# A change to a kernel

A Trainium2 kernel in raw Bass. Each change is traced through the code before it is run; then its result is given, and at the end why.

## The inputs

From the reference program:

~~~python
D_MODEL = 1024
BATCH = 1
SEQ = 512
DEPTH = 1
D_MIX = D_MODEL
D_LRU = D_MIX // 2
D_CONV = D_MIX - D_LRU
LRU_HEADS = 8
LRU_HEAD_DIM = D_LRU // LRU_HEADS
LRU_CONV_WIDTH = 4
LRU_C = 8.0
LRU_A_MIN = 0.9
LRU_A_MAX = 0.999
CONV_GROUPS = 8
CONV_GROUP_DIM = D_CONV // CONV_GROUPS
CONF_KERNEL = 31
PEER_HEADS = 8
PEER_N_KEYS = 128
PEER_N_EXPERTS = PEER_N_KEYS ** 2
PEER_D_QUERY = 256
PEER_HALF = PEER_D_QUERY // 2
PEER_TOPK = 16
PEER_BLOCK = 128
EPS = 1e-6
DEPTH_2 = 2
N_A_LAYERS = (DEPTH_2 + 1) // 2
N_B_LAYERS = DEPTH_2 - N_A_LAYERS
HEAD_DIM = 64
N_HEADS = D_MODEL // HEAD_DIM
N_KV = 4
GQA_R = N_HEADS // N_KV
KV_DIM = N_KV * HEAD_DIM
NUM_BUCKETS = 32
MAX_DISTANCE = 2048
CMP_BLOCK = 32
CMP_STRIDE = 16
CMP_HIDDEN = 256
SEL_BLOCK = 64
SEL_TOPN = 8
SEL_Q_CHUNK = 16
FORCE_BONUS = 100.0
WIN = 256
BAND_BLOCK = 128
DILATIONS = ((128, 1), (512, 4), (2048, 16))
N_DIL = len(DILATIONS)
FFN_HIDDEN = -(-8 * D_MODEL // (3 * 256)) * 256
RMS_EPS = 1e-6
def setup_inputs(seed=0):
    out = dict(first_inputs(seed))
    for name, value in second_inputs(seed + 1).items():
        if name != "x":
            out[name + "_2"] = value
    return out
def setup_inputs(seed=0):
    import zlib
    import numpy as np
    out = dict(_drawn_inputs(seed))
    spreads = {}
    factors = {'lru_b_rg': 6.112,
     'lru_b_ig': 5.395,
     'beta_lru': 2.999,
     'beta_conv': 2.772,
     'a_b_gate_2': 3.275,
     'a_pe_k_2': 8.0,
     'kv_norm_2': 4.103}
    for name, (base, spread) in spreads.items():
        noise = np.random.default_rng([zlib.crc32(name.encode()), seed]).standard_normal(out[name].shape)
        drawn = base * np.exp(spread * noise) if base else spread * noise
        out[name] = __import__('jax').numpy.asarray(drawn.astype(out[name].dtype))
    for name, factor in factors.items():
        out[name] = (out[name] * factor).astype(out[name].dtype)
    return out
~~~

## The kernel

This version passes the check below. Parts that the changes do not touch are left out, as marked.

~~~python
from contextlib import ExitStack
import numpy as np
import concourse.bass as bass
from concourse import mybir
P = 128
ALU = mybir.AluOpType
ACT = mybir.ActivationFunctionType
F32 = mybir.dt.float32
F32R = mybir.dt.float32r
I32 = mybir.dt.int32
U32 = mybir.dt.uint32
AX_X = mybir.AxisListType.X
T = 512
TT = T // P
D = 1024
DK = D // P
# ... lines 17 to 20 left out
PH, NKEY, TOPK = 8, 128, 16
SLOTS = PH * TOPK
HP = 2 * PH
NH, DH, NKV = 16, 64, 4
GR = NH // NKV
FK = 2816 // P
NBUCKET = 32
NCMP = (T - 32) // 16 + 1
CMP_POS = 32
# ... lines 30 to 46 left out
VEC = {}
_at = 0
for _name, _n in (("mix_g", DK), ("lru_w", LRU_TAPS * LK), ("lru_b", LK), ("b_rg", 2 * LK), ("b_ig", 2 * LK),
                  ("lam", 2 * LK), ("conf_w", CONF_TAPS * LK), ("conf_b", LK), ("conf_g", LK), ("conf_nb", LK),
                  ("beta_lru", LK), ("beta_conv", LK), ("ffn_g", DK), ("fin1_g", DK), ("a_mix_g", DK),
                  ("b_mix_g", DK), ("a_ffn_g", DK), ("b_ffn_g", DK), ("kv_g", DK), ("fin2_g", DK)):
    VEC[_name] = _at
# ... lines 54 to 60 stand in the diff
_u = _o = 0
for _name, _n, _k in STREAM:
    FIRST_UNIT[_name], FIRST_TILE[_name] = _u, _o
    _u += _n
    _o += _n // 2 if _k == 11 else _n
ARENA = 32000
# ... lines 67 to 80 stand in the diff
class Steps:
    def __init__(self, eng, sem):
        self.eng, self.sem, self.base, self.k = eng, sem, 0, 0
    def do(self, ins):
        ins.then_inc(self.sem, 1)
# ... lines 86 to 94 left out
        self.s, self.start, self.end, self.per = steps, start, end, per
    def __enter__(self):
        self.before = self.s.base, self.s.k
# ... lines 98 to 105 left out
def program(nc, t):
    with ExitStack() as ctx:
        def sb(name, shape, dtype=F32):
            return ctx.enter_context(nc.sbuf_tensor(name, shape, dtype))
        def sem(name):
            return ctx.enter_context(nc.semaphore(name))
        ps = ctx.enter_context(nc.psum_tensor("ps", [P, 8, 512], F32))
# ... lines 113 to 116 left out
        sq = sb("sq", [P, DK, T])
        rstd = sb("rstd", [P, T])
        std = sb("std", [P, T])
        ring = sb("ring", [P, RING, 11 * P])
        vec = sb("vec", [P, NVEC])
        consts = sb("consts", [P, NCONST])
        held = sb("held", [P, 7])
        in_gain, first_gain2 = sb("in_gain", [P, DK]), sb("first_gain2", [P, DK])
# ... lines 125 to 129 left out
        arena = sb("arena", [P, ARENA])
        rows_dram = nc.dram_tensor("bias_rows", (NH, ROWLEN), F32).ap()
        ident = consts[:, 0:P]
# ... lines 133 to 136 left out
        eps = consts[:, 4 * P + TOPK:4 * P + TOPK + 1]
        flip = consts[:, 4 * P + TOPK + 1:5 * P + TOPK + 1]
        center = consts[:, 5 * P + TOPK + 1:]
        class Region:
            def __init__(self, at=0):
                self.at = at
            def take(self, *shape):
                size = int(np.prod(shape))
                ap = arena[:, self.at:self.at + size]
                self.at += size
                assert self.at <= ARENA, self.at
                names = "abcd"[:len(shape)]
                if len(shape) > 1:
                    ap = ap.rearrange(f"p ({' '.join(names)}) -> p {' '.join(names)}",
                                      **dict(zip(names[:-1], shape[:-1])))
                return ap
# ... lines 153 to 160 left out
        def bank(b):
            return ps[:, b, :]
# ... lines 163 to 179 left out
        low = e.take(4, 2 * D)
        qT = low[:, 3, :].rearrange("p (a b) -> p a b", b=T)
        q_first = low[:, 3, :].rearrange("p (a b) -> p a b", b=P)
        skT = e.take(HP, NKEY)
# ... lines 184 to 204 left out
        proj = a.take(20, T)
        vtok = a.take(2, TT, 256)
        hg = a.take(2, 2, 2, 2 * NCMP)
# ... lines 208 to 233 stand in the diff
        n_hi, n_lo = rounded("n_hi", n_at, DK, T), rounded("n_lo", sq_at, DK, T)
        at = [arena_at + 4 * f.at + 4 * x for x in (0, FK * T)] + [arena_at + 4 * (ARENA - 11 * P * x) for x in (4, 2)]
# ... lines 236 to 255 left out
        w_landed = [sem(f"w_landed{j}") for j in range(RING)]
        unit_done = sem("unit_done")
        tile_drained = sem("tile_drained")
        split_hi, split_lo = sem("split_hi"), sem("split_lo")
        n_split_hi, n_split_lo = sem("n_split_hi"), sem("n_split_lo")
        square_ready, square_added, mean_done, root_done = (sem(x) for x in (
            "square_ready", "square_added", "mean_done", "root_done"))
# ... lines 263 to 269 stand in the diff
        sigb_ready, glu_ready, xc_ready = sem("sigb_ready"), sem("glu_ready"), sem("xc_ready")
        gates_ready, gates_read, a_ready, w_ready, root_ready = (sem(x) for x in (
# ... lines 272 to 284 left out
        def stream(pe, name, rhs):
            _, units, kt = next(s for s in STREAM if s[0] == name)
# ... lines 287 to 304 left out
        def split_rests(pool, name):
            _, units, kt = next(s for s in STREAM if s[0] == name)
            with pool.Fori(0, units // RING) as i:
                for j in range(RING):
                    pool.wait_ge(split_hi, split_units[name] + RING * i + j + 1)
                    pool.tensor_tensor(w_lo[:, j % 2, 0:kt * P], ring[:, j, 0:kt * P], w_hi[:, j % 2, 0:kt * P],
                                       ALU.subtract).then_inc(split_lo, 1)
        def act_stage(act, name, feed=(), first=None, drain=None, unroll=False):
            _, units, kt = next(s for s in STREAM if s[0] == name)
            u0, rounds = FIRST_UNIT[name], units // RING
            def hi(i, no):
                j = no % RING
                act.wait_ge(w_landed[j], 16 * (u0 // RING + 1 + i + no // RING))
                act.wait_ge(unit_done, u0 + RING * i + no - 1)
                act.copy(w_hi[:, j % 2, 0:kt * P], ring[:, j, 0:kt * P]).then_inc(split_hi, 1)
            def body(i, drain, last=False):
                for j in range(RING):
                    if not last or j + 2 < RING:
                        hi(i, j + 2)
                    if drain:
                        drain(i, j)
            for x in range(2):
                if feed:
                    feed[x]()
                hi(0, x)
            if feed:
                feed[2]()
            body(0, first)
            if unroll:
                for i in range(1, rounds - 1):
                    body(i, drain)
            else:
# ... lines 337 to 343 stand in the diff
        def split_high(act, name, k):
            act.activation(n_hi[:, k, :], hs[k], ACT.Copy, scale=GAIN[name][:, k:k + 1]).then_inc(n_split_hi, 1)
        def split_low(dve, name, k):
            dve.wait_ge(n_split_hi, split_tiles[name] + k + 1)
            dve.scalar_tensor_tensor(out=n_lo[:, k, :], in0=hs[k], scalar=GAIN[name][:, k:k + 1], in1=n_hi[:, k, :],
                                     op0=ALU.mult, op1=ALU.subtract).then_inc(n_split_lo, 1)
# ... lines 350 to 376 left out
        def split_unit(pe, name, i, j, hi, lo, first=None, read=None):
            _, units, kt = next(s for s in STREAM if s[0] == name)
            o0, c0, two = FIRST_TILE[name], split_units[name], kt == 11
            if two and j % 2 == 0:
                pe.wait_ge(tile_drained, o0 + 2 * i + j // 2 - 1)
            elif not two:
                wait_tile(pe, o0 + RING * i + j)
            pe.wait_ge(split_lo, c0 + RING * i + j + 1)
            passes = [(k, w, r) for k in range(kt) for w, r in ((w_hi, hi), (w_hi, lo), (w_lo, hi))]
            if first:
                passes = ([(k, w, hi) for k in range(kt) for w in (w_hi, w_lo)] + [(k, w_hi, lo) for k in range(kt)])
            for no, (k, w, r) in enumerate(passes):
                x, cols = k + kt * (j % 2) if two else k, slice(k * P, (k + 1) * P)
                if first and w is w_hi:
                    pe.wait_ge(n_split_hi if r is hi else n_split_lo, split_tiles[first] + k + 1)
                mm = pe.matmul(bank(j // 2 if two else j), w[:, j % 2, cols], r[:, x, :],
                               start=no == 0 and not (two and j % 2),
                               stop=no == len(passes) - 1 and not (two and not j % 2))
                if read and no % 3 == 2 and k < kt - 1:
                    mm.then_inc(read, 1)
            mm.then_inc(unit_done, 1)
        def stream_split(pe, name, hi, lo, start=0, end=None):
            _, units, kt = next(s for s in STREAM if s[0] == name)
            with pe.Fori(start, units // RING if end is None else end) as i:
                for j in range(RING):
                    split_unit(pe, name, i, j, hi, lo)
        def unit_full(eng, name, i, j):
            eng.wait_ge(unit_done, FIRST_UNIT[name] + RING * i + j + 1)
        def add_residual(dve, name, ks=range(DK)):
# ... lines 406 to 427 left out
        ex_ready, ex_done, ids_ready = (sem(x) for x in ("ex_ready", "ex_done", "ids_ready"))
        uv_landed = [sem(f"uv_landed{p}") for p in range(ALL_PAIRS)]
        dots_ready, gel_ready, diag_ready, uv_used = (sem(x) for x in ("dots_ready", "gel_ready", "diag_ready", "uv_used"))
        acc_ready = sem("acc_ready")
        acc_turned, peer_added = sem("acc_turned"), sem("peer_added")
# ... lines 433 to 440 stand in the diff
        REST_FROM, REST_TO = 5, 63
        QUERY_STEPS = HP * DK
        def query_steps(no):
            if not REST_FROM <= no < REST_TO:
# ... lines 445 to 450 stand in the diff
        ALL_SCORES = PH + 2 * PH
        def place_of(no):
# ... lines 453 to 464 stand in the diff
                if x == 0:
                    pe.wait_ge(tile_drained, QO - 1 if hd < 2 else QO + 2 * (hd - 1))
                pe.wait_ge(w_landed[u % RING], 16 * ((QU + u) // RING + 1))
                for k in range(DK):
                    if u == 0:
                        pe.wait_ge(ffn_ready, k + 1)
                    mm = pe.matmul(ps[:, 2 + hd % 2, P * x:P * x + P], ring[:, u % RING, k * P:(k + 1) * P], n[:, k, 0:P],
# ... lines 472 to 539 left out
            def turn_sum(tt):
                for q in range(2):
# ... lines 542 to 544 left out
                    for j in range(4):
                        tr = pe.transpose(ps[:, 5 + q, P * j:P * j + P], acc[q][:, P * j:P * j + P], ident)
                    tr.then_inc(acc_turned, 1)
            def bias_row(c):
                if c == 0:
                    pe.wait_ge(rel_in, 16)
                    pe.wait_ge(rel_neg, 1)
                pe.wait_ge(onehot_in, 16 * (c // 4 + 1))
# ... lines 553 to 560 stand in the diff
                    bias_row(BIAS_AT.index(no))
                if no < HP - 2 * HEADS_FIRST:
# ... lines 563 to 565 left out
                for step in query_steps(no):
                    rest_query(*divmod(step, DK))
# ... lines 568 to 578 stand in the diff
                act.wait_ge(peer_added, 2 * (TT - 1))
            if k >= 2:
                act.wait_ge(square_added, x - 3)
            dst = sums_a[:, 2 + which if k else which, 0:EARLY]
            if which:
                act.activation(dst, h[:, k, 0:EARLY], ACT.Square, scale=col("fin1_g", k)).then_inc(square_ready, 1)
# ... lines 585 to 595 left out
        def peer_act(act):
# ... lines 597 to 643 left out
            def gelu(no):
# ... lines 645 to 647 left out
                act.activation(gel[:, p, :], dots[:, p, :], ACT.Gelu_apprx_tanh,
                               scale=tok_scale[:, tt:tt + 1]).then_inc(gel_ready, 1)
            def keep_row(c):
                act.wait_ge(row_ready, c + 1)
# ... lines 652 to 658 stand in the diff
                    size = min(HALF_ROWS, ROWLEN - HALF_ROWS * x)
                    act.dma_start(rows_dram[:, HALF_ROWS * x:HALF_ROWS * x + size],
                                  rowbuf[0:NH, 0:size]).then_inc(rows_stored, 16)
            def keep_sum(tt):
                for q in range(2):
                    act.wait_ge(uv_used, TILE_GROUPS * (tt + 1))
# ... lines 665 to 670 stand in the diff
                if no in (4, 6):
                    keep_first_scores(HEADS_FIRST + no // 2 - 2)
# ... lines 673 to 677 left out
                    keep_rest_scores(REST_SCORES[no - 1])
                if hd + 2 < TT * ROUNDS and g == 4:
# ... lines 680 to 685 stand in the diff
                    keep_row(BIAS_AT.index(no - 1))
            keep_sum(TT - 1)
        def retrieve(dve, step, tt, i):
            dve.wait_ge(scores_drained, i + 1 if tt == 0 else PH + 2 * (i + 1))
# ... lines 690 to 770 left out
        def peer_dve(dve, step):
# ... lines 772 to 777 left out
            def add_sum(tt):
                for q in range(2):
                    dve.wait_ge(acc_turned, 2 * tt + q + 1)
                    part = h[:, 4 * q:4 * q + 4, P * tt:P * tt + P]
                    dve.tensor_tensor(part, ps[:, 5 + q, :].rearrange("p (a b) -> p a b", a=4), part,
                                      ALU.add).then_inc(peer_added, 1)
            for no in range(ALL_GROUPS):
                tt, hd, g = no // TILE_GROUPS, no // GROUPS, no % GROUPS
                dot_products(dve, no)
                if hd + 2 < TT * ROUNDS:
                    if g == 0:
                        parts = retrieve(dve, step, *divmod(hd + 2, ROUNDS))
                    next(parts)
# ... lines 791 to 797 stand in the diff
            early_add(dve, 2 * DK - 1)
            add_sum(TT - 1)
        def peer_pool(pool):
            pool.wait_ge(ylru_ready, LK)
            pool.dma_start(skT, t["sub_keys"]).then_inc(sk_in, 16)
            def gather(no):
# ... lines 804 to 809 left out
                if no % GROUPS == 0:
                    pool.wait_ge(ids_ready, no // GROUPS + 1)
                for r in range(PAIR):
                    pool.indirect_dma_start(uvrow[p][r], None, t["peer_uv"],
                                            bass.IndirectOffsetOnAxis(ap=expert_id[:, tt, slot + r:slot + r + 1], axis=0)
# ... lines 815 to 828 stand in the diff
            for j in range(RING):
                split_unit(pe, f"{l}_up", 0, j, n_hi, n_lo, first=None if j else f"{l}_ffn")
# ... lines 831 to 833 left out
            pe.wait_ge(tile_drained, FIRST_TILE[f"{l}_up"] + 2 * FK)
# ... lines 835 to 1136 left out
        def attn_tables(sp, L):
# ... lines 1138 to 1140 left out
            for it in range(8):
# ... lines 1142 to 1144 left out
                if L is LA:
                    sp.dma_start(tabA[:, x, :, 0:512], toeplitz(head, "sel", 512)).then_inc(L.tab_in[x], 16)
                    sp.dma_start(tabA[:, x, :, 512:896], toeplitz(head, "win", 384)).then_inc(L.tab_in[x], 16)
                else:
                    sp.dma_start(tabB0[x], toeplitz(head, "dil0", 256)).then_inc(L.tab_in[x], 16)
                    sp.dma_start(tabB[:, x, :, 0:512], toeplitz(head, "dil1", 512)).then_inc(L.tab_in[x], 16)
                    sp.dma_start(tabB[:, x, :, 512:1024], toeplitz(head, "dil2", 512)).then_inc(L.tab_in[x], 16)
        wg_in, w1_in, w2_in, pe_in, tcmp_in = (sem(x) for x in ("wg_in", "w1_in", "w2_in", "pe_in", "tcmp_in"))
        gl_ready, gl_biased, gate_ready, vt_turned, vt_copied, cin_ready, hc_ready, hg_ready, cmp_ready, cmp_copied = (
# ... lines 1154 to 1173 stand in the diff
            if scale is None:
                dve.tensor_tensor(to.rearrange("p o t -> p (o t)"), bank(j), rstd[:, :], ALU.mult).then_inc(tile_drained, 1)
            else:
                src, by = (x.rearrange("p (a t) -> p a t", a=TT)[:, :, ::-1] for x in (bank(j), rstd[:, :]))
                dve.scalar_tensor_tensor(out=to.rearrange("p o (a t) -> p (o a) t", a=TT), in0=src, scalar=scale, in1=by,
                                         op0=ALU.mult, op1=ALU.mult).then_inc(tile_drained, 1)
        def drain_units(dve, name, dst, start, end, scale=None):
# ... lines 1181 to 1216 stand in the diff
                for tile in range(2):
                    pe.matmul(ps[64 * half:64 * half + 64, 4, 0:62], w2[:, 0, tile, :], hg[:, 0, tile, half, :],
                              start=tile == 0, stop=tile == 1)
            for g in range(NKV):
                u, half = divmod(g, 2)
                for tile in range(2):
                    mm = pe.matmul(ps[0:NCMP, 5, 64 * g:64 * g + 64], hg[:, 1, tile, half, NCMP * u:NCMP * u + NCMP],
                                   w2[:, 1, tile, :], start=tile == 0, stop=tile == 1)
            mm.then_inc(cmp_ready, 1)
            pe.wait_ge(gate_ready, 1)
            pe.wait_ge(vt_copied, 4)
# ... lines 1228 to 1266 stand in the diff
            step.settle()
            step.do(dve.tensor_tensor(last, last, spread(first_gain2[:, :], P), ALU.mult))
            step.settle()
            dve.tensor_reduce(sums_a[:, 1, EARLY:T], last.rearrange("p k t -> p t k"), AX_X, ALU.add).then_inc(square_added, 1)
            first_rstd, ratio = sums_a[:, 2, :], sums_a[:, 3, :]
            dve.wait_ge(root_done, MEANS["a_mix"])
# ... lines 1273 to 1276 left out
            dve.wait_ge(mean_done, MEANS["a_mix"] + 1)
            dve.tensor_tensor(ratio, ratio, bank(5), ALU.mult).then_inc(ratio_ready, 1)
            dve.wait_ge(root_done, MEANS["a_mix"] + 1)
            step.do(dve.reciprocal(rstd[:, :], std[:, :]))
# ... lines 1281 to 1290 stand in the diff
                    for ab in range(2):
                        ins = dve.tensor_tensor(
                            cin[64 * ab:64 * ab + 64, kv, 2 * (g % 2) + g // 2, :].rearrange("p (b c) -> p b c", c=16),
# ... lines 1294 to 1325 stand in the diff
            for x in range(8):
# ... lines 1327 to 1333 stand in the diff
                split_unit(pe, "kv", 0, j, n_hi, n_lo, first=None if j else "kv")
                if j == 0:
# ... lines 1336 to 1341 left out
            pe.wait_ge(tile_drained, FIRST_TILE["kv"] + 12)
            turn_values(pe, kvB, (6, 8, 10), 3, vt_turned_b, vt_copied_b)
            stream_split(pe, "b_q", n_hi, n_lo, start=1)
            pe.wait_ge(tile_drained, FIRST_TILE["b_q"] + 24)
# ... lines 1346 to 1384 left out
            pool.wait_ge(tile_drained, FIRST_TILE["b_q"] + 24)
# ... lines 1386 to 1390 left out
        def _(sp):
            def load_x(k):
                sp.dma_start(h[:, 2 * k:2 * k + 2, :], t["x"][:, 2 * k:2 * k + 2, :]).then_inc(x_in[k], 16)
            for name, units, kt in STREAM:
                u0 = FIRST_UNIT[name]
                if name == "a_out":
                    layer_a_sp(sp)
# ... lines 1398 to 1404 stand in the diff
                            sp.wait_ge(row_ready, 4)
# ... lines 1406 to 1412 stand in the diff
                    sp.dma_start(ring[:, j, 0:kt * P],
                                 t[name][bass.ds(RING * i + j, 1)].rearrange("u p c -> p (u c)")).then_inc(w_landed[j], 16)
# ... lines 1415 to 1422 left out
                if name == "w_out":
                    for j in range(RING):
                        load(0, j, False)
                    for j in range(RING):
# ... lines 1427 to 1437 stand in the diff
                        load(i, j, False)
            for k in range(0, DK, 2):
                sp.wait_ge(n_ready, k + 1)
                sp.dma_start(t["out"][:, k:k + 1, :], n[:, k:k + 1, :]).then_inc(out_done, 16)
            sp.wait_ge(out_done, 16 * DK)
        @block.tensor
        def _(pe):
            def project(u):
# ... lines 1446 to 1448 left out
                for k in range(DK):
                    if u == 0:
                        pe.wait_ge(mix_ready, k + 1)
                    mm = pe.matmul(bank(u % RING), ring[:, u % RING, k * P:(k + 1) * P], ns[k], start=k == 0, stop=k == DK - 1)
# ... lines 1453 to 1500 left out
                    wait_tile(pe, FIRST_TILE["w_out"] + u)
# ... lines 1502 to 1824 left out
                dve.wait_ge(tile_drained, FIRST_TILE["w_out"] + k + 1)
# ... lines 1826 to 1879 left out
def units(w, order=None):
    w = np.asarray(w)
    k, o = w.shape[0] // P, w.shape[1] // P
    u = w.reshape(k, P, o, P).transpose(2, 1, 0, 3).reshape(o, P, k * P)
    return np.ascontiguousarray(u if order is None else u[list(order)])
def columns(v):
    return np.asarray(v).reshape(-1, P).T
def paired(w, axis):
    w = np.moveaxis(np.asarray(w), axis, 0)
    w = w.reshape(2, 2, GR, DH, *w.shape[1:])
    w = w.transpose(0, 2, 1, 3, *range(4, w.ndim)).reshape(NH * DH, *w.shape[4:])
    return np.moveaxis(w, 0, axis)
# ... lines 1892 to 1899 left out
        cols = at + np.arange(len(d))
# ... lines 1901 to 1921 left out
def layout(i):
    g = {k: np.asarray(v) for k, v in i.items()}
    vec = [g["mix_norm_g"][0], g["lru_conv_w"][0], g["lru_conv_b"][0], g["lru_b_rg"][0], g["lru_b_ig"][0],
           g["lru_lambda"][0], g["conf_conv_w"][0], g["conf_conv_b"][0], g["conf_norm_g"][0], g["conf_norm_b"][0],
           g["beta_lru"][0], g["beta_conv"][0], g["ffn_norm_g"][0], g["final_norm_g"], g["norm_mix_2"][0],
           g["norm_mix_2"][1], g["norm_ffn_2"][0], g["norm_ffn_2"][1], g["kv_norm_2"], g["final_norm_2"]]
    gw = np.stack([g["lru_w_rg"][0], g["lru_w_ig"][0]], 1).reshape(2, 2, LK, 2, 64, 64)
    gw = gw.transpose(3, 4, 0, 1, 2, 5).reshape(2, 64, 4 * LK, 64)
    a_in = g["a_w_in_2"][0]
# ... lines 1931 to 1941 left out
    return {
# ... lines 1943 to 1946 left out
        "w_in": units(g["w_in"][0], in_order),
        "w_out": out_halves(units(g["w_out"][0])),
# ... lines 1949 to 1955 stand in the diff
                                   .transpose(1, 3, 0, 2, 4).reshape(P, 2, CMP_POS // 2, 256)),
        "w2": np.ascontiguousarray(np.stack([g["a_w2_k_2"][0], g["a_w2_v_2"][0]]).reshape(2, 2, P, DH)
# ... lines 1958 to 1976 left out
~~~

## The check

Each version is built for the chip and then run in the instruction-level simulator with its race detector on. The run must end, and the outputs must be finite and agree with the reference within bounds. A version can fail by a data race, a semaphore race, a deadlock, NaN or inf, wrong values, a read of memory that it has not written, or a refusal by the build. The simulator fills memory that was never written with NaN and refuses most reads of bytes that still belong to an earlier tile.

## Change 1, to the kernel above

~~~diff
--- before.py
+++ after.py
@@ -54,7 +54,7 @@
     _at += _n
 NVEC = _at
 RING = 4
-STREAM = (("w_in", 16, DK), ("w_out", 8, DK), ("w_q", 32, DK), ("a_in", 20, DK), ("a_out", 8, DK),
+STREAM = (("w_in", 16, DK), ("w_out", 8, DK), ("w_q", 32, DK), ("a_in", 40, DK), ("a_out", 8, DK),
           ("a_up", 44, DK), ("a_down", 16, 11), ("kv", 12, DK), ("b_q", 24, DK), ("b_out", 8, DK),
           ("b_up", 44, DK), ("b_down", 16, 11))
 FIRST_UNIT, FIRST_TILE = {}, {}
@@ -67,14 +67,16 @@
 PAIR = 2
 GROUPS = TOPK // PAIR
 EARLY_PAIRS, ALL_PAIRS = 4, 7
-EARLY_GROUPS = 68
+EARLY_GROUPS, LATE_GROUPS = 68, 176
+IN_ORDER = (8, 9, 10, 11, 14, 15, 18, 19, 12, 13, 16, 17) + tuple(range(8))
+IN_UNITS = len(IN_ORDER)
 DIAGS = 4
 POOL_TAPS = (15, 15, 12, 4)
 PRODS = 4
 HALF_ROWS = 2048
 NROWCHUNK = -(-ROWLEN // 512)
 NCONST = 6 * P + TOPK + 1
-SPLIT = (("a_in", "a_mix"), ("a_up", "a_ffn"), ("a_down", None), ("kv", "kv"), ("b_q", "b_mix"),
+SPLIT = (("a_up", "a_ffn"), ("a_down", None), ("kv", "kv"), ("b_q", "b_mix"),
          ("b_up", "b_ffn"), ("b_down", None))
 def spread(ap, n):
     return ap.unsqueeze(len(ap.shape)).broadcast_to(list(ap.shape) + [n])
@@ -208,26 +210,31 @@
         kcmp = a.take(2, NCMP)
         vcmp = a.take(256)
         gateA = a.take(TT, 3 * NH)
-        w2 = a.take(2, 2, DH)
-        pe2 = a.take(2, CMP_POS)
-        wg = a.take(DK, 3 * NH)
         after = a.at
-        w1 = a.take(2, CMP_POS // 2, 256)
-        cin = a.take(2, NKV, NCMP * 16)
+        small = sq[:, 0:2, :].rearrange("p a b -> p (a b)")
+        wg = small[:, 0:3 * NH * DK].rearrange("p (a b) -> p a b", a=DK)
+        pe2 = small[:, 384:448].rearrange("p (a b) -> p a b", a=2)
+        w2 = small[:, 448:704].rearrange("p (a b c) -> p a b c", a=2, b=2)
+        relb = small[:, 704:704 + NH]
+        early = Region(20 * T)
+        in_early = [early.take(T - P) for _ in range(15)]
+        in_early += [Region(ARENA - (T - P)).take(T - P)] + [ring[:, j, D:D + T - P] for j in range(RING)]
+        assert e.at <= ARENA - (T - P)
+        wide = Region(early.at)
+        w1 = wide.take(2, CMP_POS // 2, 256)
+        cin = wide.take(2, NKV, NCMP * 16)
         a2 = Region(after)
         pA, ptA = a2.take(3, 2 * 928), a2.take(2, 16 * P)
         mxA, denA, invA = a2.take(3, 2, 3), a2.take(3, 2, 3), a2.take(3, 2, 3)
-        assert max(a.at, a2.at) <= ARENA - 4 * 11 * P
-        assert after <= 14000
-        relb = Region(14000).take(NH)
-        tail = Region(28 * T)
-        onehot, rowbuf = tail.take(HALF_ROWS), tail.take(HALF_ROWS)
-        tabA = Region(ARENA - 4 * 11 * P).take(2, 2, 896)
+        onehot, rowbuf = low[:, 3, :], skT.rearrange("p a b -> p (a b)")
+        tables = Region(ARENA - 4 * 896)
+        assert max(a2.at, wide.at) <= tables.at
+        tabA = tables.take(2, 2, 896)
         attn = sq
         f = Region()
         scaled, silu, gated = f.take(2, T), f.take(2, T), f.take(2, T)
         sums_f = arena[:, 0:3 * T].rearrange("p (a b) -> p a b", a=3)
-        sums_a = arena[:, 20 * T:24 * T].rearrange("p (a b) -> p a b", a=4)
+        sums_a = sq[:, 2:6, :]
         def rounded(name, at, *shape):
             assert at % 32 == 0
             return nc.alloc_sbuf_tensor_at(name, [P, *shape], F32R, offset=at)
@@ -263,7 +270,7 @@
         in_gain_ready, ratio_ready, turned_rstd, kv_read, wg_scaled = (sem(x) for x in (
             "in_gain_ready", "ratio_ready", "turned_rstd", "kv_read", "wg_scaled"))
         gated_ready, hid_hi_ready, hid_ready = sem("gated_ready"), sem("hid_hi_ready"), sem("hid_ready")
-        fin_ready, n_ready = sem("fin_ready"), sem("n_ready")
+        fin_ready, n_ready, in_ready = sem("fin_ready"), sem("n_ready"), sem("in_ready")
         dve_step, act_step = sem("dve_step"), sem("act_step")
         rel_neg, row_ready, row_copied, rows_stored = sem("rel_neg"), sem("row_ready"), sem("row_copied"), sem("rows_stored")
         gw_zero, gb_in = sem("gw_zero"), sem("gb_in")
@@ -337,7 +344,7 @@
                 with act.Fori(1, rounds - 1) as i:
                     body(i, drain)
             body(rounds - 1, drain, last=True)
-        GAIN = {"a_mix": in_gain, **{x: vec[:, VEC[x + "_g"]:VEC[x + "_g"] + DK] for x in ("a_ffn", "kv", "b_mix", "b_ffn")}}
+        GAIN = {x: vec[:, VEC[x + "_g"]:VEC[x + "_g"] + DK] for x in ("a_ffn", "kv", "b_mix", "b_ffn")}
         SQUARES = {"a_mix": 0, "a_ffn": 17, "kv": 25, "b_ffn": 33, "fin2": 41}
         ADDS = {"a_mix": 0, "a_ffn": 15, "kv": 22, "b_ffn": 29, "fin2": 36}
         MEANS = {"mix": 1, "conv": 2, "lru": 3, "tok": 4, "a_mix": 5, "a_ffn": 7, "kv": 8, "b_ffn": 9, "fin2": 10}
@@ -433,8 +440,14 @@
         ROUNDS = PH
         TILE_GROUPS = ROUNDS * GROUPS
         ALL_GROUPS = TT * TILE_GROUPS
-        LOOKUPS_DONE = ALL_GROUPS - 2 * GROUPS
-        BIAS_AT = [ALL_GROUPS - x for x in (13, 12, 11, 10, 7, 6, 5, 4)]
+        LAST_TILE = ALL_GROUPS - TILE_GROUPS
+        BIAS_AT = [LATE_GROUPS + x for x in (4, 5, 6, 7, 10, 11, 12, 13)]
+        GATE_AT = {LAST_TILE - 48 + x: (x // 2, x % 2) for x in range(4)}
+        GATE_AT.update({LAST_TILE + 8 + x: (2, x) for x in range(2)})
+        WG_AT = LAST_TILE - 96
+        RHS_AT = LAST_TILE + 8
+        IN_FROM, IN_TO = LAST_TILE + 10, ALL_GROUPS - 1
+        AU, AO = FIRST_UNIT["a_in"], FIRST_TILE["a_in"]
         QU, QO = FIRST_UNIT["w_q"], FIRST_TILE["w_q"]
         REST_U, REST_O = QU + HP, QO + HP
         HEADS_FIRST = 6
@@ -445,6 +458,12 @@
                 return range(0)
             per = REST_TO - REST_FROM
             return range(QUERY_STEPS * (no - REST_FROM) // per, QUERY_STEPS * (no - REST_FROM + 1) // per)
+        def in_steps(no):
+            if not IN_FROM <= no < IN_TO:
+                return range(0)
+            per = IN_TO - IN_FROM
+            return range(IN_UNITS * DK * (no - IN_FROM) // per, IN_UNITS * DK * (no - IN_FROM + 1) // per)
+        KEEP_IN = {no + 1: step // DK for no in range(ALL_GROUPS) for step in in_steps(no) if step % DK == DK - 1}
         query_group = {step: no for no in range(REST_TO) for step in query_steps(no)}
         KEEP_QUERY = {query_group[DK * u + DK - 1] + 1: u for u in range(HP)}
         REST_SCORES = {query_group[2 * DK * hd + 2 * DK - 1] + 2: hd for hd in range(PH)}
@@ -453,12 +472,20 @@
             tt, x = divmod(no, TILE_GROUPS)
             return tt, x * PAIR
         def pair_of(no):
-            return no % EARLY_PAIRS if no < EARLY_GROUPS else (no - EARLY_GROUPS + EARLY_PAIRS) % ALL_PAIRS
+            if EARLY_GROUPS <= no < LATE_GROUPS:
+                return (no - EARLY_GROUPS + EARLY_PAIRS) % ALL_PAIRS
+            return no % EARLY_PAIRS
         last_use, landings = {}, []
         for no in range(ALL_GROUPS):
             before = last_use.get(pair_of(no))
             last_use[pair_of(no)] = no
             landings.append((before, 1 if before is None else landings[before][1] + 1))
+        EARLY = P * (TT - 1)
+        def gate_logits(pe, tt, ks):
+            for k in ks:
+                mm = pe.matmul(ps[:, 7, 48 * tt:48 * tt + 48], h[:, k, P * tt:P * tt + P], wg[:, k, :],
+                               start=k == 0, stop=k == DK - 1)
+            return mm
         def peer_pe(pe):
             def first_query(u):
                 hd, x = divmod(u, 2)
@@ -553,8 +580,18 @@
                 if c >= 2:
                     pe.wait_ge(row_copied, c - 1)
                 w = min(512, ROWLEN - 512 * c)
-                pe.matmul(ps[0:NH, 4 + 3 * (c % 2), 0:w], relb[0:NBUCKET + 1, :],
+                pe.matmul(ps[0:NH, 4 + c % 2, 0:w], relb[0:NBUCKET + 1, :],
                           onehot[0:NBUCKET + 1, 512 * (c % 4):512 * (c % 4) + w], start=True, stop=True).then_inc(row_ready, 1)
+            def early_in(p, k):
+                if k == 0:
+                    pe.wait_ge(tile_drained, AO + p - 1)
+                    pe.wait_ge(w_landed[p % RING], 16 * ((AU + p) // RING + 1))
+                if p == 0:
+                    pe.wait_ge(in_ready, k + 1)
+                mm = pe.matmul(ps[:, p % 2, 0:EARLY], ring[:, p % RING, k * P:(k + 1) * P], n[:, k, 0:EARLY],
+                               start=k == 0, stop=k == DK - 1)
+                if k == DK - 1:
+                    mm.then_inc(unit_done, 1)
             for no in range(ALL_GROUPS):
                 weighted_rows(no)
                 if no in BIAS_AT:
@@ -568,11 +605,18 @@
                 if no in REST_SCORES:
                     rest_scores(REST_SCORES[no])
                 if no >= TILE_GROUPS and no % TILE_GROUPS == 5:
+                    if no > LAST_TILE:
+                        pe.wait_ge(row_copied, NROWCHUNK)
                     turn_sum(no // TILE_GROUPS - 1)
+                if no in GATE_AT:
+                    tt, part = GATE_AT[no]
+                    pe.wait_ge(wg_scaled, 1)
+                    pe.wait_ge(peer_added, 2 * (tt + 1))
+                    gate_logits(pe, tt, range(4 * part, 4 * part + 4))
+                for step in in_steps(no):
+                    early_in(*divmod(step, DK))
             turn_sum(TT - 1)
-            pe.wait_ge(row_copied, NROWCHUNK)
         SUMS_FROM = ALL_GROUPS - 2 * DK
-        EARLY = P * (TT - 1)
         def early_square(act, x):
             k, which = divmod(x, 2)
             if x == 0:
@@ -652,7 +696,7 @@
                 if c == 4:
                     act.wait_ge(rows_stored, 16)
                 w, x = min(512, ROWLEN - 512 * c), c // 4
-                act.mul(rowbuf[0:NH, 512 * (c % 4):512 * (c % 4) + w], ps[0:NH, 4 + 3 * (c % 2), 0:w],
+                act.mul(rowbuf[0:NH, 512 * (c % 4):512 * (c % 4) + w], ps[0:NH, 4 + c % 2, 0:w],
                         -1.0).then_inc(row_copied, 1)
                 if c in (3, NROWCHUNK - 1):
                     act.wait_ge(row_copied, c + 1)
@@ -665,6 +709,14 @@
                     if tt:
                         act.wait_ge(acc_turned, 2 * tt)
                     act.copy(acc[q], bank(2 * (tt % 2) + q)).then_inc(acc_ready, 1)
+            def early_rhs(k):
+                act.wait_ge(peer_added, 2 * (TT - 1))
+                act.wait_ge(uv_used, last_use[5] + 1)
+                act.activation(n[:, k, 0:EARLY], h[:, k, 0:EARLY], ACT.Copy,
+                               scale=in_gain[:, k:k + 1]).then_inc(in_ready, 1)
+            def keep_early_in(p):
+                act.wait_ge(unit_done, AU + p + 1)
+                act.copy(in_early[p], ps[:, p % 2, 0:EARLY]).then_inc(tile_drained, 1)
             for no in range(ALL_GROUPS):
                 gelu(no)
                 hd, g = divmod(no, GROUPS)
@@ -680,6 +732,11 @@
                     exps(hd + 2)
                 if no >= TILE_GROUPS and no % TILE_GROUPS == 3:
                     keep_sum(no // TILE_GROUPS - 1)
+                if RHS_AT <= no < RHS_AT + 4:
+                    for k in range(2 * (no - RHS_AT), 2 * (no - RHS_AT) + 2):
+                        early_rhs(k)
+                if no in KEEP_IN:
+                    keep_early_in(KEEP_IN[no])
                 if no >= SUMS_FROM:
                     early_square(act, no - SUMS_FROM)
                 if no - 1 in BIAS_AT:
@@ -791,7 +848,7 @@
                 weights(dve, no)
                 if tt and no % TILE_GROUPS == 7:
                     add_sum(tt - 1)
-                if no == LOOKUPS_DONE:
+                if no == LATE_GROUPS:
                     dve.memset(relb[NBUCKET:NBUCKET + 1, :], NEG).then_inc(rel_neg, 1)
                 if no > SUMS_FROM:
                     early_add(dve, no - 1 - SUMS_FROM)
@@ -815,14 +872,14 @@
                                             ).then_inc(uv_landed[p], 16)
             for no in range(ALL_GROUPS):
                 gather(no)
-                if no == ALL_GROUPS - TILE_GROUPS + GROUPS:
+                if no == WG_AT:
                     pool.dma_start(wg, t["a_gate"]).then_inc(wg_in, 16)
                     pool.dma_start(pe2, t["pe"]).then_inc(pe_in, 16)
                     pool.dma_start(w2, t["w2"]).then_inc(w2_in, 16)
-            pool.wait_ge(wg_in, 16)
-            pool.wait_ge(in_gain_ready, 1)
-            for k in range(DK):
-                pool.tensor_scalar(wg[:, k, :], wg[:, k, :], in_gain[:, k:k + 1], None, ALU.mult).then_inc(wg_scaled, 1)
+                if no == WG_AT + GROUPS:
+                    pool.wait_ge(wg_in, 16)
+                    pool.wait_ge(in_gain_ready, 1)
+                    pool.tensor_tensor(wg, wg, spread(in_gain[:, :], 3 * NH), ALU.mult).then_inc(wg_scaled, 1)
         silu_ready = {x: sem(f"silu_ready_{x}") for x in "ab"}
         def swiglu_pe(pe, l):
             x = "ab".index(l)
@@ -1154,20 +1211,20 @@
             sem(x) for x in ("gl_ready", "gl_biased", "gate_ready", "vt_turned", "vt_copied", "cin_ready", "hc_ready",
                              "hg_ready", "cmp_ready", "cmp_copied"))
         vt_turned_b, vt_copied_b, gate_flipped = sem("vt_turned_b"), sem("vt_copied_b"), sem("gate_flipped")
-        def turn_values(pe, src, first, groups, turned, copied):
+        def turn_values(pe, src, first, groups, turned, copied, banks=(6, 7)):
             for q in range(2 * groups):
                 x, tp = divmod(q, 2)
                 if q >= 2:
                     pe.wait_ge(copied, q - 1)
                 for j in range(4):
                     tt, gp = 2 * tp + j // 2, j % 2
-                    tr = pe.transpose(ps[:, 6 + q % 2, P * j:P * j + P], src[:, first[x] + gp, P * tt:P * tt + P], ident)
+                    tr = pe.transpose(ps[:, banks[q % 2], P * j:P * j + P], src[:, first[x] + gp, P * tt:P * tt + P], ident)
                 tr.then_inc(turned, 1)
-        def copy_values(dve, dst, groups, turned, copied):
+        def copy_values(dve, dst, groups, turned, copied, banks=(6, 7)):
             for q in range(2 * groups):
                 x, tp = divmod(q, 2)
                 dve.wait_ge(turned, q + 1)
-                dve.tensor_copy(dst[:, x, 2 * tp:2 * tp + 2, :], bank(6 + q % 2)).then_inc(copied, 1)
+                dve.tensor_copy(dst[:, x, 2 * tp:2 * tp + 2, :], bank(banks[q % 2])).then_inc(copied, 1)
         def drain_unit(dve, name, dst, i, j, scale=None):
             unit_full(dve, name, i, j)
             to = dst[:, bass.ds(RING * i + j, 1), :]
@@ -1181,36 +1238,43 @@
             with dve.Fori(start, end) as i:
                 for j in range(RING):
                     drain_unit(dve, name, dst, i, j, scale)
+        IN_BANKS = (0, 1, 2, 3, 6)
+        def last_columns(p):
+            return ps[:, IN_BANKS[p // 4], P * (p % 4):P * (p % 4) + P]
+        def hidden(kv, tile):
+            at = NKV * NCMP * (2 * kv + tile)
+            return ps[:, 0, at:at + NKV * NCMP]
         def layer_a_pe(pe):
-            for j in range(RING):
-                split_unit(pe, "a_in", 0, j, n_hi, n_lo, first=None if j else "a_mix")
-                if j == 0:
+            pe.wait_ge(peer_added, 2 * TT)
+            gate_logits(pe, TT - 1, range(DK)).then_inc(gl_ready, 1)
+            pe.wait_ge(in_ready, DK + 1)
+            pe.wait_ge(tile_drained, AO + IN_UNITS)
+            for p in range(IN_UNITS):
+                pe.wait_ge(w_landed[p % RING], 16 * ((AU + IN_UNITS + p) // RING + 1))
+                for k in range(DK):
+                    mm = pe.matmul(last_columns(p), ring[:, p % RING, k * P:(k + 1) * P], n[:, k, EARLY:T],
+                                   start=k == 0, stop=k == DK - 1)
+                mm.then_inc(unit_done, 1)
+                if p == 5:
                     pe.wait_ge(square_added, ADDS["a_ffn"])
                     for x in range(2):
                         pe.matmul(bank(4 + x), ones_d, sums_a[:, x, :], start=True, stop=True).then_inc(mean_done, 1)
-            pe.wait_ge(wg_scaled, DK)
-            for tt in range(TT):
-                for k in range(DK):
-                    mm = pe.matmul(ps[:, 6, 48 * tt:48 * tt + 48], h[:, k, P * tt:P * tt + P], wg[:, k, :],
-                                   start=k == 0, stop=k == DK - 1)
-            mm.then_inc(gl_ready, 1)
-            stream_split(pe, "a_in", n_hi, n_lo, start=1)
-            pe.wait_ge(tile_drained, FIRST_TILE["a_in"] + 1)
+            pe.wait_ge(tile_drained, AO + IN_UNITS + 1)
             for tt in range(TT):
                 tr = pe.transpose(ps[:, 5, P * tt:P * tt + P], rstd[:, P * tt:P * tt + P], ident)
             tr.then_inc(turned_rstd, 1)
-            pe.wait_ge(gl_biased, 1)
-            pe.wait_ge(tile_drained, FIRST_TILE["a_in"] + 20)
-            turn_values(pe, proj, (14, 18), 2, vt_turned, vt_copied)
             pe.wait_ge(w1_in, 16)
             for kv in range(2):
                 pe.wait_ge(cin_ready, kv + 1)
                 for tile in range(2):
                     for p in range(CMP_POS // 2):
-                        mm = pe.matmul(ps[:, 2 * kv + tile, 0:NKV * NCMP], w1[:, kv, p, P * tile:P * tile + P],
+                        mm = pe.matmul(hidden(kv, tile), w1[:, kv, p, P * tile:P * tile + P],
                                        cin[:, kv, :, p:p + 16 * (NCMP - 1) + 1:16], start=p == 0,
                                        stop=p == CMP_POS // 2 - 1)
                     mm.then_inc(hc_ready, 1)
+            pe.wait_ge(tile_drained, AO + IN_UNITS + 12)
+            turn_values(pe, proj, (14, 18), 2, vt_turned, vt_copied, (1, 2))
+            pe.wait_ge(gl_biased, 1)
             pe.wait_ge(w2_in, 16)
             pe.wait_ge(hg_ready, 4)
             for half in range(2):
@@ -1228,39 +1292,34 @@
             pe.matmul(ps[:, 7, 0:TT * 48], flip, gateA.rearrange("p a b -> p (a b)"), start=True,
                       stop=True).then_inc(gate_flipped, 1)
             pe.wait_ge(cmp_copied, 2)
+            pe.wait_ge(tile_drained, AO + 2 * IN_UNITS)
             attn_pe(pe, LA)
             pe.wait_ge(LA.o_drained, 8)
             stream(pe, "a_out", [attn[:, k, :] for k in range(DK)])
         def layer_a_act(act):
-            def first(ks):
-                for k in ks:
-                    act.wait_ge(peer_added, 2 * (TT - 1) + 1 + k // 4)
-                    split_high(act, "a_mix", k)
-            def last_squares():
-                act.wait_ge(square_added, 2 * DK - 2)
-                act.activation(sums_a[:, 2:4, :].rearrange("p a b -> p (a b)").rearrange("p (k t) -> p k t", k=DK),
-                               h[:, :, EARLY:T], ACT.Square).then_inc(square_ready, 1)
-                act.wait_ge(mean_done, MEANS["a_mix"])
-                act.activation(std[:, :], bank(4), ACT.Sqrt, bias=eps).then_inc(root_done, 1)
-            def second_root(i, j):
-                if j == 0:
-                    act.wait_ge(ratio_ready, 1)
-                    act.activation(std[:, :], sums_a[:, 3, :], ACT.Sqrt, bias=eps).then_inc(root_done, 1)
-            act_stage(act, "a_in", (lambda: first([0]), lambda: first(range(1, DK)), last_squares), second_root)
+            act.wait_ge(square_added, 2 * DK - 2)
+            act.wait_ge(peer_added, 2 * TT)
+            act.activation(sums_a[:, 2:4, :].rearrange("p a b -> p (a b)").rearrange("p (k t) -> p k t", k=DK),
+                           h[:, :, EARLY:T], ACT.Square).then_inc(square_ready, 1)
+            act.wait_ge(mean_done, MEANS["a_mix"])
+            act.activation(std[:, :], bank(4), ACT.Sqrt, bias=eps).then_inc(root_done, 1)
+            act.wait_ge(ratio_ready, 1)
+            act.activation(std[:, :], sums_a[:, 3, :], ACT.Sqrt, bias=eps).then_inc(root_done, 1)
             act.wait_ge(gl_biased, 1)
             act.activation(gateA, gateA, ACT.Sigmoid).then_inc(gate_ready, 1)
+            act.wait_ge(tile_drained, AO + IN_UNITS + 10)
             for kv in range(2):
                 for tile in range(2):
                     act.wait_ge(hc_ready, 2 * kv + tile + 1)
-                    act.activation(hg[:, kv, tile].rearrange("p a b -> p (a b)"), ps[:, 2 * kv + tile, 0:NKV * NCMP],
+                    act.activation(hg[:, kv, tile].rearrange("p a b -> p (a b)"), hidden(kv, tile),
                                    ACT.Gelu_apprx_tanh).then_inc(hg_ready, 1)
             act.wait_ge(cmp_ready, 1)
             act.copy(kcmp, ps[:, 4, 0:62]).then_inc(cmp_copied, 1)
             act.copy(vcmp[0:NCMP, :], ps[0:NCMP, 5, 0:256]).then_inc(cmp_copied, 1)
             attn_act(act, LA)
         def layer_a_dve(dve, step):
-            for k in range(DK):
-                split_low(dve, "a_mix", k)
+            dve.wait_ge(peer_added, 2 * TT)
+            dve.tensor_tensor(n[:, :, EARLY:T], h[:, :, EARLY:T], spread(in_gain[:, :], P), ALU.mult).then_inc(in_ready, 1)
             dve.wait_ge(square_ready, SQUARES["a_ffn"])
             last = sums_a[:, 2:4, :].rearrange("p a b -> p (a b)").rearrange("p (k t) -> p k t", k=DK)
             step.do(dve.tensor_reduce(sums_a[:, 0, EARLY:T], last.rearrange("p k t -> p t k"), AX_X, ALU.add))
@@ -1281,10 +1340,25 @@
             step.settle()
             step.do(dve.tensor_tensor(rstd[:, :], rstd[:, :], first_rstd, ALU.mult))
             step.settle()
-            drain_units(dve, "a_in", proj, 0, 2, -DH ** -0.5)
-            drain_units(dve, "a_in", proj, 2, 3)
+            dve.wait_ge(rows_stored, 32)
+            dve.wait_ge(tile_drained, AO + IN_UNITS)
+            def drain_in(p):
+                u = IN_ORDER[p]
+                for cols, src in ((slice(0, EARLY), in_early[p]), (slice(EARLY, T), last_columns(p))):
+                    to, by = proj[:, u, cols], rstd[:, cols]
+                    if src is not in_early[p]:
+                        dve.wait_ge(unit_done, AU + IN_UNITS + p + 1)
+                    if u < 8:
+                        to = to.rearrange("p (a t) -> p a t", t=P)
+                        src, by = (x.rearrange("p (a t) -> p a t", t=P)[:, :, ::-1] for x in (src, by))
+                        ins = dve.scalar_tensor_tensor(out=to, in0=src, scalar=-DH ** -0.5, in1=by, op0=ALU.mult, op1=ALU.mult)
+                    else:
+                        ins = dve.tensor_tensor(to, src, by, ALU.mult)
+                ins.then_inc(tile_drained, 1)
+            for p in range(4):
+                drain_in(p)
             dve.wait_ge(pe_in, 16)
-            dve.wait_ge(tile_drained, FIRST_TILE["a_in"] + 12)
+            dve.wait_ge(tile_drained, AO + IN_UNITS + 4)
             for kv in range(2):
                 for g in range(NKV):
                     rows = slice(64 * (g % 2), 64 * (g % 2) + 64)
@@ -1294,32 +1368,30 @@
                             proj[rows, 8 + 2 * kv + g // 2, 16 * ab:16 * ab + 16 * NCMP].rearrange("p (b c) -> p b c", c=16),
                             pe2[rows, kv, 16 * ab:16 * ab + 16].unsqueeze(1).broadcast_to([64, NCMP, 16]), ALU.add)
                 ins.then_inc(cin_ready, 1)
-            drain_units(dve, "a_in", proj, 3, 4)
+            for p in range(4, IN_UNITS):
+                drain_in(p)
             dve.wait_ge(gl_ready, 1)
             for k in range(DK):
                 step.do(dve.scalar_tensor_tensor(out=hs[k], in0=hs[k], scalar=col("fin1_g", k), in1=first_rstd,
                                                  op0=ALU.mult, op1=ALU.mult))
             step.settle()
-            drain_units(dve, "a_in", proj, 4, 5)
             dve.wait_ge(turned_rstd, 1)
             step.do(dve.tensor_copy(rstd_tok[:, :], ps[:, 5, 0:T:P]))
             step.settle()
             dve.wait_ge(gb_in, 16)
             for tt in range(TT):
-                ins = dve.scalar_tensor_tensor(out=gateA[:, tt, :], in0=ps[:, 6, 48 * tt:48 * tt + 48],
+                ins = dve.scalar_tensor_tensor(out=gateA[:, tt, :], in0=ps[:, 7, 48 * tt:48 * tt + 48],
                                                scalar=rstd_tok[:, tt:tt + 1], in1=gate_bias[:, :], op0=ALU.mult, op1=ALU.add)
             ins.then_inc(gl_biased, 1)
-            copy_values(dve, vtok, 2, vt_turned, vt_copied)
+            copy_values(dve, vtok, 2, vt_turned, vt_copied, (1, 2))
             dve.wait_ge(gate_flipped, 1)
             step.do(dve.tensor_copy(gateA.rearrange("p a b -> p (a b)"), ps[:, 7, 0:TT * 48]))
             step.settle()
             dve.wait_ge(tcmp_in, 128)
             attn_dve(dve, step, LA)
         def layer_a_pool(pool):
-            pool.wait_ge(peer_added, 2 * TT)
-            pool.wait_ge(rows_stored, 32)
+            pool.wait_ge(uv_used, ALL_GROUPS)
             pool.dma_start(w1, t["w1"]).then_inc(w1_in, 16)
-            split_rests(pool, "a_in")
             attn_pool(pool, LA)
         def layer_a_sp(sp):
             sp.wait_ge(rows_stored, 32)
@@ -1327,7 +1399,7 @@
                 src = bass.AP(tensor=rows_dram.tensor, offset=ROW_AT["cmp"] + x,
                               ap=[[CMP_LEN, 16], [ROWLEN, NH], [1, CMP_COLS]])
                 sp.dma_start(tcmp[16 * x:16 * x + 16, :, :], src).then_inc(tcmp_in, 16)
-            sp.wait_ge(unit_done, FIRST_UNIT["a_in"] + 20)
+            sp.wait_ge(tile_drained, AO + 2 * IN_UNITS)
             attn_tables(sp, LA)
         def layer_b_pe(pe):
             for j in range(RING):
@@ -1398,7 +1470,7 @@
                 if name == "b_out":
                     layer_b_sp(sp)
                 if name == "a_in":
-                    sp.wait_ge(ids_ready, TT * PH)
+                    sp.wait_ge(uv_used, last_use[4] + 1)
                     sp.dma_start(relb[0:NBUCKET, :], t["rel_bias_2"]).then_inc(rel_in, 16)
                     for x in range(2):
                         if x:
@@ -1406,7 +1478,7 @@
                         size = min(HALF_ROWS, ROWLEN - HALF_ROWS * x)
                         sp.dma_start(onehot[0:NBUCKET + 1, 0:size],
                                      t["onehot"][:, HALF_ROWS * x:HALF_ROWS * x + size]).then_inc(onehot_in, 16)
-                    sp.wait_ge(uv_used, ALL_GROUPS)
+                    sp.wait_ge(uv_used, last_use[6] + 1)
                 def load(i, j, first, past=0):
                     if not first:
                         sp.wait_ge(unit_done, u0 + past + RING * i + j - RING + 1)
@@ -1427,11 +1499,11 @@
                         sp.wait_ge(half_done, j + 1)
                         load(1, j, True)
                     continue
-                if name == "w_q":
+                if name in ("w_q", "a_in"):
                     for part in range(2):
-                        with sp.Fori(0, HP // RING) as i:
+                        with sp.Fori(0, units // 2 // RING) as i:
                             for j in range(RING):
-                                load(i, j, False, HP * part)
+                                load(i, j, False, units // 2 * part)
                     continue
                 with sp.Fori(1 if u0 == 0 else 0, units // RING) as i:
                     for j in range(RING):
@@ -1949,7 +2021,7 @@
         "w_q": units(g["peer_w_q"][0]),
         "sub_keys": np.ascontiguousarray(g["peer_sub_keys"][0].transpose(3, 0, 1, 2).reshape(P, HP, NKEY)),
         "peer_uv": np.ascontiguousarray(np.concatenate([g["peer_u"][0], g["peer_v"][0]], 1)),
-        "a_in": units(np.concatenate([paired(a_in[:, :D], 1), a_in[:, D:D + 1536]], 1)),
+        "a_in": units(np.concatenate([paired(a_in[:, :D], 1), a_in[:, D:D + 1536]], 1), IN_ORDER),
         "a_gate": np.ascontiguousarray(a_in[:, D + 1536:].reshape(DK, P, 3 * NH).transpose(1, 0, 2)),
         "pe": np.ascontiguousarray(np.stack([np.tile(g["a_pe_k_2"][0].T, (2, 1)), np.tile(g["a_pe_v_2"][0].T, (2, 1))], 1)),
         "w1": np.ascontiguousarray(np.stack([g["a_w1_k_2"][0], g["a_w1_v_2"][0]]).reshape(2, 2, CMP_POS // 2, DH, 256)
~~~

### Trace

1. Hunks in order.
 - STREAM: a_in 20 to 40 units. SPLIT drops a_in.
 - New LATE_GROUPS, IN_ORDER, IN_UNITS.
 - Layout: wg, pe2, w2, relb move into sq[:, 0:2]; sums_a to sq[:, 2:6]; in_early is new; onehot and rowbuf become low[:, 3] and skT; tabA and w1/cin are re-placed.
 - New semaphore in_ready.
 - GAIN loses a_mix; pair_of shrinks to 4 pairs from group 176.
 - peer_pe: bias rows to banks 4/5, gate logits to bank 7, early_in to banks 0/1.
 - peer_act: early_rhs, keep_early_in. peer_pool: wg scaled inside the loop.
 - layer_a: last 128 columns in banks 0-3 and 6, hidden in bank 0, turns in banks 1/2.
 - SP: new waits, a_in loaded in two parts. Host layout: IN_ORDER.

2. Unit and tile counts. w_in 16, w_out 8, w_q 32 give AU = AO = 56. The a_in stage adds 20 early and 20 late units, so a_out starts at 96, a multiple of 4. `load(i, j, False, units // 2 * part)` runs i = 0..4 twice and reads DRAM rows 0..19 each time, waiting on unit_done 56 + past + 4i + j - 3. The w_landed targets 16*((56+p)//4+1) and 16*((76+p)//4+1) start at 240 and 320, and 76 is a multiple of 4, so the slot is p % 4 in both. For w_q, units // 2 = 16 = HP, as before.

3. Groups. ALL_GROUPS 256, LAST_TILE 192, WG_AT 96, RHS_AT 200, IN_FROM 202, IN_TO 255. 160 steps over 53 groups is three or four per group, so at most one unit ends in a group and KEEP_IN has no key collision. Step 159 falls in group 254 and its keep in 255, inside the loop.

4. pair_of. Between 68 and 175 the pair is (no-64) % 7; last uses are pair 4 at 173, 5 at 174, 6 at 175. Group 176 takes pair 0, last used at 169; `landings` derives its counts from last_use. SP waits uv_used 174 before relb/onehot and 176 before ring loads; ACT waits uv_used 175 before writing n. Which pair lies where is left out; the guards fit low[3], n and ring.

5. Does SP deadlock? relb is loaded after group 173, bias row 0 is at 180, and the second onehot half waits row_ready 4 (group 183) before row 4 at 186. Ring loads follow, needed at 202. PE at 197 waits row_copied 8, which ACT reaches after group 190. All go forward.

6. early_in hand run. p = 0 waits tile_drained 55 and in_ready 1..8. ACT raises in_ready in its groups 200-203 after peer_added 6, which comes from add_sum(2) at DVE group 199, fed by turn_sum(2) at PE 197. p = 2 reuses bank 0 and waits tile_drained 57, meaning p = 0 kept. Banks 0/1 held tile 2's sums; keep_sum(2) read them before acc_ready, hence before peer_added 6. Tile 3 accumulates in banks 2/3. No overlap.

7. Bank 5: bias rows at 181 against DVE's read in add_sum(1) at 135. rel_neg is raised by DVE at 176, later in its queue, and row 0 waits for it. turn_sum(2) writes bank 5 only after row_copied 8. Closed.

8. Bank 7 gate groups: tile 0 at 144-145, tile 1 at 146-147, tile 2 at 200-201, tile 3 in layer_a. Each group completes before the next `start`, so clearing the bank's bits loses no partial sum, under the Trainium skill's PSUM rule. DVE reads only after gl_ready. wg_scaled is waited; peer_added 2, 4, 6 exist by 71, 135, 199. The producer of in_gain_ready is left out; if it came after group 104 the Pool would stall, and no printed line says so.

9. in_early space. Fifteen tiles cover 10240..16000, one 31616..32000, four ring[:, j, 1024:1408] (exactly 11*P wide, and a_in loads only 0:1024). What peer data lies at 10240..16000 is left out. The previous version wrote wg near 13600 at group 200, and onehot from 14336 only after the last ids. New tiles reach 14336 at p = 10, about group 231, when most of tile 3's heads are retrieved. Each ACT write also follows gelu(no), which depends on DVE's dots of that group. No printed overlap.

10. Reuse after draining. vtok (10240..12288) is written by DVE after all drain_in. hg (12288..12784) overlaps p = 5 and 6; ACT waits AO+30, so p <= 9 are drained. tabA overlaps in_early[15]; SP waits AO+40. proj covers rowbuf if skT is low; `dve.wait_ge(rows_stored, 32)` covers it.

11. w1's DMA now waits only uv_used 256, not peer_added 8. Could acc, still being copied, lie in 16000..24192? Its address is left out, so this stays an open risk.

12. Layer A order. in_ready 9 comes from DVE after peer_added 8, which itself follows PE's use of in_ready 8, so its increments are ordered. tile_drained passes from ACT to DVE at the wait AO+20. cin uses proj 8..11, which IN_ORDER puts at p = 0..3. turn_values reads 14, 15, 18, 19, p = 4..7, behind AO+32. gl_ready, turned_rstd and hidden are issued before the turns that DVE answers later, so no cycle forms.

13. Same-bank access. The drain of p = 4 reads bank 1 after unit_done 81, while PE may be writing p = 5..7 in that bank. hidden(0, 1) may be written in bank 0 while ACT reads hidden(0, 0). The bytes differ. The Trainium skill says such accesses collide when simultaneous. For hidden, ACT waits AO+30, six drains after cin_ready 2, but no wait orders it behind the last hidden matmul. For the drains, the mean is issued after p = 5, and a chain of roots, four drains and sixteen cin additions precedes p = 4's drain, so PE is normally well past bank 1. No semaphore forces this; a strict bank check could object.

14. Shapes and values. EARLY = 384 splits into three 128 blocks for the reversal. `src is not in_early[p]` compares the same object. The Pool's spread in_gain is [P, 8, 48], as wg is. sq[:, 0:2] holds 384+64+256+16 = 720 of 1024. Gate logits read h before DVE scales it behind gl_ready.

15. Weighing. Counts, orders and values close. What stays open is same-bank access separated by timing (step 13) and unseen addresses for w1 (step 11); both would be a data race. The riskiest new access is in_early over peer scratch, ordered through gelu(no) and closed at reuse by `act.wait_ge(tile_drained, AO + IN_UNITS + 10)` and AO+40. A pass is the likelier result.

Verdict before the run: it passes the check (chance of passing: 66 in 100).

### Result

The version failed with a data race.

~~~text
PsumBankConflict: PSUM bank conflict (core 0): DVE READ(ps) and the earlier PE WRITE(ps) both use PSUM bank 1, partitions 0-31, and nothing orders them: the earlier instruction is PE instruction #1897 and engine DVE is only synchronized with PE instructions through #1881.
Prior Instruction I-3233 :  PE Matmult out=[dt.float32@ps_set+896:[[4096, 128], [1, 128]]] in=[dt.float32@n_set+3968:[[4096, 128], [1, 128]], dt.float32@ring_set+5120:[[5632, 128], [1, 128]]] start_tensor_calc=False stop_tensor_calc=True tile_size=(128, 128) tile_position=(0, 0)  update:S[unit_done]++1
Current Instruction I-15045 : DVE TensorTensor wait:S[unit_done]>=81 out=[dt.float32@arena_set+7552:[[32000, 128], [1, 128]]] in=[dt.float32@ps_set+512:[[4096, 128], [1, 128]], dt.float32@rstd_set+384:[[512, 128], [1, 128]]] op=AluOpType.mult  update:S[tile_drained]++1
~~~

## Trying a fix

Step 13 found it: the DVE read at `unit_done` 81 is p = 4's drain, and the PE write at `ps_set+896` is p = 7, also bank 1. Each drain must wait for its bank's last unit; the `hidden` reads in bank 0 need all four `hc_ready` counts.

~~~diff
--- before.py
+++ after.py
@@ -1311,5 +1311,5 @@
             for kv in range(2):
                 for tile in range(2):
-                    act.wait_ge(hc_ready, 2 * kv + tile + 1)
+                    act.wait_ge(hc_ready, 4)
                     act.activation(hg[:, kv, tile].rearrange("p a b -> p (a b)"), hidden(kv, tile),
                                    ACT.Gelu_apprx_tanh).then_inc(hg_ready, 1)
@@ -1348,5 +1348,5 @@
                     to, by = proj[:, u, cols], rstd[:, cols]
                     if src is not in_early[p]:
-                        dve.wait_ge(unit_done, AU + IN_UNITS + p + 1)
+                        dve.wait_ge(unit_done, AU + IN_UNITS + 4 * (p // 4) + 4)
                     if u < 8:
                         to = to.rearrange("p (a t) -> p a t", t=P)
~~~

The drains now wait for `unit_done` 80, 84, 88, 92 and 96, the ends of the five banks. PE reaches all of them without any late drain, and reaches `hc_ready` 4 before it waits for `hg_ready`, so neither wait closes a cycle. Later writes to banks 0, 1 and 2 already wait for their drains. The remaining risk is a second fault further on, in attention's reuse of the re-placed arena, whose code is largely left out. Chance of passing: 80 in 100.

The patched version passed the check.

The run confirms that the patched version is free of the reported conflict under the check; it was not run on a chip. Waiting for a bank's last unit cures the fault. It is one way to meet the rule, which asks only for an order in either direction, or for a different bank or quadrant; the "must" above is too strong. It gives up draining one unit while later units fill the same bank, and `act.wait_ge(hc_ready, 4)` gives up the overlap of kv 0's Gelu with kv 1's matmuls. That hunk was not tested alone.

## Why change 1 failed

The Trainium skill's PSUM page decides it: engines must be ordered per bank × quadrant, and disjoint columns still collide when simultaneous. Before the change each `a_in` unit of a round of four had its own `bank(j)`, and each hidden tile its own bank `2 * kv + tile`, so a wait for one's own output sufficed. Nothing excludes a meeting on a chip, since p = 6 and 7 wait on ring DMAs; whether the accesses would meet there is not run.

The trace in hindsight. Step 13 found the very pair of accesses and the rule, then discounted both: "so PE is normally well past bank 1. No semaphore forces this". It treated a chain of DVE work as good enough in place of an order. Its "p = 5..7" is one unit too long: DVE waits for `mean_done` of a matmul issued after p = 5, so only p = 6 and 7 were unordered. It also looked at bank 1 alone, while the drains from banks 2, 3 and 6 lacked the same order. The drain's own wait, with no DVE wait on p = 6 or 7, settles it for a check that demands an ordering. Step 15 then wrote "Counts, orders and values close", weighed a certain missing order as merely open, and named `in_early` the riskiest access.

The `hidden` reads in step 13 are the same slip: all four tiles lie in bank 0, and ACT could read tile 0 at `hc_ready` 1 while PE wrote the next. No run showed that fault alone, because the drain failed first; the patched version closes it with the wait for four. The w1 doubt in step 11 was not borne out: the patched version leaves that DMA's wait as it was, and the check reported no race there.

To carry over. When a change packs several matmul outputs into one PSUM bank, check that each access by another engine is ordered, before or after, against every write to the same bank and quadrant, not merely against the write of its own columns. Elapsed work on the reader's queue is no substitute for that order.
